# A change to a kernel

A Trainium2 kernel in raw Bass for eight cores. Each change is traced through the code before it is run; then its result is given, and at the end why.

## The inputs

From the reference program:

~~~python
D_MODEL = 1024
BATCH = 8
SEQ = 2048
DEPTH = 2
N_A = max(1, DEPTH // 2)
N_B = DEPTH - N_A
D_CONV = D_MODEL
CONV_K = 3
N_HEADS = 16
HEAD_DIM = D_MODEL // N_HEADS
D_ATTN = N_HEADS * HEAD_DIM
Q_BLOCK = 128
EPS = 1e-6
def setup_inputs(seed: int = 0) -> dict:
    key = jax.random.key(seed)
    ks = jax.random.split(key, 20)
    D = D_MODEL
    nrm = lambda k, shape, s: jax.random.normal(k, shape, jnp.float32) * s
    return {
        "x": nrm(ks[0], (BATCH, SEQ, D), 1.0),
        "c": nrm(ks[1], (BATCH, D), 1.0),
        "a_mod_w": nrm(ks[2], (N_A, D, 3 * D), 0.02),
        "a_mod_b": nrm(ks[3], (N_A, 3 * D), 0.01),
        "a_norm_g": 1.0 + nrm(ks[4], (N_A, D), 0.02),
        "a_w_in": nrm(ks[5], (N_A, D, 4 * D_CONV), D ** -0.5),
        "a_conv_w": nrm(ks[6], (N_A, CONV_K, D_CONV), CONV_K ** -0.5),
        "a_w_out": nrm(ks[7], (N_A, D_CONV, D), D_CONV ** -0.5),
        "kv_mod_w": nrm(ks[8], (D, 2 * D), 0.02),
        "kv_mod_b": nrm(ks[9], (2 * D,), 0.01),
        "kv_norm_g": 1.0 + nrm(ks[10], (D,), 0.02),
        "w_kv": nrm(ks[11], (D, 2 * D_ATTN), D ** -0.5),
        "b_mod_w": nrm(ks[12], (N_B, D, 3 * D), 0.02),
        "b_mod_b": nrm(ks[13], (N_B, 3 * D), 0.01),
        "b_norm_g": 1.0 + nrm(ks[14], (N_B, D), 0.02),
        "b_w_qz": nrm(ks[15], (N_B, D, 2 * D_ATTN), D ** -0.5),
        "b_w_out": nrm(ks[16], (N_B, D_ATTN, D), D_ATTN ** -0.5),
        "final_norm_g": 1.0 + nrm(ks[17], (D,), 0.02),
    }
~~~

## The kernel

This version passes the check below. Parts that the changes do not touch are left out, as marked.

~~~python
import contextlib
import numpy as np
import concourse.bass as bass
import concourse.mybir as mybir
from concourse.bass_utils import run_bass_kernel_spmd
F32 = mybir.dt.float32
BF16 = mybir.dt.bfloat16
AF = mybir.ActivationFunctionType
ALU = mybir.AluOpType
D = 1024
S = 2048
NB = 8
TT = 512
NTT = S // TT
EPS = 1e-6
NSTG = 6
RING = 4096
ARENA = 52336
NX, NL, NZG = 6, 5, 8
NY, NSQ = 14, 4
GMA, GMKV, GMB = 0, 8, 16
GORDER = [1, 2, 3, 0]
CHUNKS = list(range(8, 16)) + list(range(0, 8)) + list(range(16, 64))
REDUCES = {8: 4, 9: 4, 10: 4, 11: 4, 12: 3, 13: 3, 14: 3, 15: 2, 16: 4, 17: 3, 18: 3, 19: 3, 20: 4, 21: 4}
OUTS = {11: (0, 0, 3), 12: (0, 3, 6), 13: (0, 6, 8), 17: (1, 0, 3), 18: (1, 3, 6), 19: (1, 6, 8), 25: (2, 0, 3), 26: (2, 3, 6), 27: (2, 6, 8)}
NORMS = [(0, 0), (1, 0), (2, 0), (3, 0), (0, 1), (1, 1), (2, 1), (3, 1)]
SQUARES = {1: 3, 2: 11, 3: 15, 4: 18, 5: 21, 6: 28}
NORMALIZE = {7: 1, 15: 2, 22: 3}
POOL_NORMALIZE = {22: (4, 0, 3), 23: (4, 3, 6), 24: (4, 6, 8), 25: (5, 0, 3), 26: (5, 3, 6), 27: (5, 6, 8)}
def squares_in(k):
    return [(no, c) for no, k0 in SQUARES.items() for c in {0: (0, 1), 1: (2, 3, 4), 2: (5, 6, 7)}.get(k - k0, ())]
EMAX = 2.0 ** 31
ZMAX = 2.0 ** 60
BIG = 2.0 ** 30
class Task:
    def __init__(self, kind, jh, tt=0, jo=0, nsteps=1, bank=True, free_at=1, after=()):
        self.kind, self.jh, self.tt, self.jo = kind, jh, tt, jo
        self.nsteps, self.bank, self.free_at = nsteps, bank, free_at
        self.after, self.bankno = list(after), 7
        self.bank_free, self.at, self.done = None, {}, False
COUNTS = {
    ("prep", 0): ["prep", "prep"], ("prep", 1): ["b3", "b3", "b3"],
    **{("prep", i): ["fold"] * 2 for i in range(2, 10)},
    ("k", 0): ["pj"], ("q", 0): ["pj"], ("v", 0): ["pj"], ("z", 0): ["pj"],
    ("k", 1): ["kq"], ("q", 1): ["kq"], ("v", 1): ["vev"], ("z", 1): ["ez", "zb"],
    ("z", 2): ["zc"], ("z", 3): ["zl"], ("z", 4): ["zs"], ("z", 5): ["zg"],
    ("out", 0): ["out"], ("out", 1): ["xb"],
    ("fin", 0): ["sq"] * 3, ("fin", 1): ["st"] * 3 + ["sq"] * 3, ("fin", 2): ["st"] * 3 + ["sq"] * 2, ("fin", 3): ["st"] * 2,
    ("fin", 4): ["ln", "rst"], ("fin", 5): ["fx"] * 3, ("fin", 6): ["fx"] * 3, ("fin", 7): ["fx"] * 2,
}
FREED_BY = {"prep": "b3", "k": "kq", "q": "kq", "v": "vev", "z": "zb", "out": "xb", "fin": "ln"}
class Waits:
    def __init__(self, e):
        self.e, self.passed = e, {}
    def wait_ge(self, sem, value):
        if value > self.passed.get(sem.name, 0):
            self.passed[sem.name] = value
            self.e.wait_ge(sem, value)
def make_units():
    return [(jh, qt, b) for jh in range(8) for qt in range(4) for b in range(2 * qt + 1, -1, -1)]
class Plan:
    def __init__(self, units, counts):
        self.units = units
        self.cnt = dict(counts)
        n = len(units)
        self.first, self.early, self.second, self.main = ({s: [] for s in range(-5, n + 2)} for _ in range(4))
        self.front_prep, self.front_after, self.front = [], [], []
        self.queue, self.outs, self.inflight = [], [], []
        self.bank_busy, self.freed = False, None
        self.task, self.chain_of = {}, {}
        self.queue_pair(0, -100)
        self.front_part()
        self.queue_pair(1, -100)
        chain = 0
        for s in range(-5, n + 2):
            self.advance(self.first[s])
            need = []
            if 0 <= s - 1 < n:
                jh, qt, b = units[s - 1]
                need.append(("v", jh, b // 2))
                self.chain_of[s - 1] = chain
                if b == 0:
                    need.append(("z", jh, qt))
            if s + 5 < n:
                jh, qt, b = units[s + 5]
                need += [("k", jh, b // 2), ("q", jh, qt)]
            self.ensure(need, self.first[s])
            if 0 <= s - 1 < n and b_is_last(units[s - 1]):
                self.end_chain(s, *units[s - 1][:2])
                chain += 1
            if self.outs and self.outs[0][0] <= s:
                self.start(self.outs, s, self.early[s])
            self.advance(self.second[s])
            if self.queue and self.queue[0][0] <= s:
                self.start(self.queue, s, self.main[s])
            else:
                self.start(self.outs, s, self.main[s])
        where = self.main[n + 1]
        while self.queue or self.outs or self.inflight:
            self.start(self.outs, 10 ** 6, where)
            self.start(self.queue, 10 ** 6, where)
            self.advance(where)
    def add(self, ready, task):
        self.queue.append([ready, task])
        self.task[(task.kind, task.jh, task.tt)] = task
    def queue_pair(self, jh, ready):
        if jh == 0:
            self.add(ready, Task("prep", 0, nsteps=10))
        for tt in range(NTT):
            self.add(ready, Task("k", jh, tt, nsteps=2, after=[self.task[("prep", jh, 0)]] if tt == 0 else ()))
            self.add(ready, Task("q", jh, tt, nsteps=2))
            self.add(ready, Task("v", jh, tt, nsteps=2))
            self.add(ready, Task("z", jh, tt, nsteps=6))
            if tt == 1 and 0 < jh < 7:
                self.add(ready, Task("prep", jh + 1, nsteps=10))
        if jh + 2 < 8:
            self.add(ready, Task("load", jh + 2, bank=False))
        elif jh == 6:
            self.add(ready, Task("wo", jh, bank=False))
    def front_part(self):
        prep = self.queue.pop(0)[1]
        prep.bankno = 6
        for i in range(prep.nsteps):
            self.step(prep, i, self.front_prep)
        after = self.task[("prep", 1, 0)] = Task("prep", 1, nsteps=10)
        after.bankno, after.bank_free = 6, ("b3", 3)
        for i in range(2):
            self.step(after, i, self.front_after)
        tasks = [t for _, t in self.queue if t.kind in "kqvz"]
        self.queue = [e for e in self.queue if e[1] not in tasks]
        sums = [Task("sum", 0, 3, jo, nsteps=4, bank=False) for jo in range(8)]
        norm = Task("norm", 0, 3, nsteps=3, bank=False)
        freed = {}
        begin = {i: [t] for i, t in enumerate(tasks[:12])}
        begin.update({14 + i: [t] for i, t in enumerate(tasks[12:])})
        for i in range(8):
            begin[i].append(sums[i])
        begin[11].append(norm)
        for i in range(24):
            self.advance(self.front)
            for t in begin.get(i, ()):
                if t.bank:
                    p = tasks.index(t)
                    t.bankno = (128 + p) % 6
                    t.bank_free = ("gemm", 128 + p - 6) if p < 6 else (FREED_BY[tasks[p - 6].kind], tasks[p - 6].at[FREED_BY[tasks[p - 6].kind]])
                self.step(t, 0, self.front)
                self.inflight.append([t, 1])
            if 4 <= i < 20 and i % 2 == 0:
                self.step(after, i // 2, self.front)
        assert not self.inflight and after.done
        self.bank_busy, self.freed = False, None
    def end_chain(self, s, jh, qt):
        if jh == 7:
            outs = [Task("out", jh, qt, jo, nsteps=2) for jo in range(8)]
            self.outs += [[s + 1, t] for t in outs]
            self.outs.append([s + 1, Task("fin", jh, qt, nsteps=8, free_at=4, after=outs)])
        if qt == 3 and jh == 6:
            self.outs.append([s, Task("wok", jh, bank=False)])
        if qt == 3 and jh + 2 < 8:
            self.queue_pair(jh + 2, s)
    def step(self, task, i, where):
        where.append((task, i))
        for name in COUNTS.get((task.kind, i), ()):
            self.cnt[name] = self.cnt.get(name, 0) + 1
            task.at[name] = self.cnt[name]
        if task.bank and i == task.free_at:
            self.freed = (FREED_BY[task.kind], task.at[FREED_BY[task.kind]])
            self.bank_busy = False
        if i == task.nsteps - 1:
            task.done = True
    def advance(self, where):
        for ent in list(self.inflight):
            self.step(ent[0], ent[1], where)
            ent[1] += 1
            if ent[0].done:
                self.inflight.remove(ent)
    def start(self, queue, s, where):
        while queue and queue[0][0] <= s:
            t = queue[0][1]
            if (t.bank and self.bank_busy) or any(not a.done for a in t.after):
                return
            queue.pop(0)
            if t.bank:
                t.bank_free, self.bank_busy = self.freed, True
            self.step(t, 0, where)
            if not t.done:
                self.inflight.append([t, 1])
            if t.bank:
                return
    def ensure(self, keys, where):
        while not all(k in self.task and self.task[k].done for k in keys):
            self.advance(where)
            self.start(self.queue, 10 ** 6, where)
def b_is_last(unit):
    return unit[2] == 0
def build_nc():
    nc = bass.Bass("TRN2", target_bir_lowering=False, dynamic_dma_scratch_size=RING)
    dram = lambda name, shape, kind: nc.dram_tensor(name, shape, F32, kind=kind).ap()
# ... lines 199 to 205 left out
    wBo_d = dram("wBo", [8, 128, D], "ExternalInput")
    out_d = dram("outT", [128, 8, S], "ExternalOutput")
    st = contextlib.ExitStack()
    with st:
        sb = lambda name, shape, dt: st.enter_context(nc.sbuf_tensor(name, shape, dt))
        xT = sb("xT_sb", [128, 8, S], F32)
        xn = sb("xn_sb", [128, NTT, 8, TT], BF16)
        vecs = sb("vecs_sb", [128, 120], F32)
        mod = sb("mod_sb", [128, 64], F32)
        der = sb("der_sb", [128, 24], F32)
        derb = sb("derb_sb", [128, 24], BF16)
        wch = sb("wch_sb", [128, 2, 8, 512], BF16)
        wo = sb("wo_sb", [128, 2, D], BF16)
        cst = sb("cst_sb", [128, 3, 128], BF16)
        scratch = sb("scratch_sb", [128, ARENA], BF16)
        ps = st.enter_context(nc.psum_tensor("ps", [128, 8, 512], F32))
# ... lines 222 to 241 left out
        kT = cb_([2, S], BF16)
# ... lines 243 to 246 left out
        NEG = cb_([1, 128], BF16)[:, 0, :]
# ... lines 248 to 267 left out
        sq = ca([NSQ, TT], BF16)
        rstd = ca([2, TT], F32)
        shbc = ca([8, 128], BF16)
        sqF = wch[:, 1, 0:3, :]
        rstdF = wch[:, 1, 4:8, :].rearrange("p a b -> p (a b)").bitcast(F32).rearrange("p (a b) -> p a b", a=2)
        WCH = lambda k: wch[:, k] if k < 2 else wchX[:, k - 2]
        WO = lambda k: wo[:, k] if k < 2 else woX[:, k - 2]
        buf_of = lambda i: i % NSTG if i < 36 else 4 + i % 2
        nth_of = [sum(buf_of(i2) == buf_of(i) for i2 in range(i + 1)) for i in range(64)]
        def stage(i):
            b = buf_of(i)
            if b < 4:
                return xT[:, 2 * b:2 * b + 2, 3 * TT:]
            return xn[:, 3, 4 * (b - 4):4 * (b - 3), :].rearrange("p a b -> p (a b)").bitcast(F32).rearrange("p (a b) -> p a b", a=2)
        def WOB(k):
            if k < 2:
                return wo[:, k]
            if k < 6:
                return wch[:, 0, 2 * k - 4:2 * k - 2, :].rearrange("p a b -> p (a b)")
            return kT[:, 0, (k - 6) * D:(k - 5) * D]
        U, SL, ONES = cst[:, 0, :], cst[:, 1, :], cst[:, 2, :]
        tl = lambda t: slice(t * TT, (t + 1) * TT)
        sem = lambda name: st.enter_context(nc.semaphore(name))
# ... lines 291 to 295 left out
        s_wob = sem("s_wob")
        s_res = sem("s_res")
        s_cst, s_gate, s_nP, s_zc, s_zg = sem("s_cst"), sem("s_gate"), sem("s_nP"), sem("s_zc"), sem("s_zg")
        s_silc, s_sq, s_ln, s_rst = sem("s_silc"), sem("s_sq"), sem("s_ln"), sem("s_rst")
        s_csb, s_sz, s_bs, s_acc, s_halo, s_carry = (sem("s_" + k) for k in ("csb", "sz", "bs", "acc", "halo", "carry"))
        s_E, s_L, s_P = sem("s_E"), sem("s_L"), sem("s_P")
# ... lines 302 to 305 left out
        s_b3, s_fold, s_vev, s_xb, s_fx = sem("s_b3"), sem("s_fold"), sem("s_vev"), sem("s_xb"), sem("s_fx")
        s_min, s_F, s_T, s_D, s_A, s_oz = (sem("s_" + k) for k in ("min", "F", "T", "D", "A", "oz"))
        s_st, s_prepA, s_g, s_oA = sem("s_st"), sem("s_prepA"), [sem("s_g%d" % g) for g in range(4)], sem("s_oA")
        s_prep, s_pj, s_out = sem("s_prep"), sem("s_pj"), sem("s_out")
        s_qk, s_m1, s_av = sem("s_qk"), sem("s_m1"), sem("s_av")
# ... lines 311 to 313 left out
        plan = Plan(units, {"sq": 64, "st": 64, "ln": 8, "rst": 8})
        c0_of = lambda u: max(0, 256 * (units[u][2] - 2 * units[u][1]))
        first = lambda u: units[u][2] == 2 * units[u][1] + 1
        last = lambda u: units[u][2] == 0
        masked = lambda u: units[u][2] >= 2 * units[u][1]
        gate = lambda jh, qt: zg[:, jh, tl(qt)]
        BG = ps[:, 7, :]
        bank = lambda t: ps[:, t.bankno, :]
        emptied = [s_csb, s_cu, s_sz, s_bs]
        def bank_emptied(w, no):
            if no >= 0:
                w.wait_ge(emptied[no % 4], no // 4 + 1)
        def normalized(w, tt):
            if tt < 2:
                w.wait_ge(s_nP, 8 * (tt + 1))
            else:
                w.wait_ge(s_nB, 8 * (tt - 1))
        def pool(e):
# ... lines 332 to 338 left out
            def load(src, j, dst, sem_w):
                for h in range(2):
                    e.dma_start(out=dst[:, 4 * h:4 * h + 4, :], in_=src[j, :, 4 * h:4 * h + 4, :]).then_inc(sem_w, 16)
# ... lines 342 to 349 left out
            for k in range(32):
# ... lines 351 to 353 left out
                if k in POOL_NORMALIZE:
                    no, c0, c1 = POOL_NORMALIZE[k]
                    tt = NORMS[no][0]
                    w.wait_ge(s_rst, no + 1)
                    w.wait_ge(s_g[3], 8 * (tt + 1))
                    w.wait_ge(s_xa, 8 * (tt + 1))
                    for c in range(c0, c1):
                        e.tensor_tensor(out=xn[:, tt, c, :], in0=xT[:, c, tl(tt)], in1=rstd[:, no % 2, :], op=ALU.mult).then_inc(s_nP, 1)
                if k in (25, 26):
                    w.wait_ge(s_g[3], k)
                    load(wB_d, k - 25, wch[:, k - 25], s_w[k - 25])
            def part(items):
                for t, i in items:
                    if t.kind == "load":
                        buf = t.jh % 2
                        w.wait_ge(s_pj, 16 * (t.jh - 1))
                        load(wB_d, t.jh, wch[:, buf], s_w[buf])
                    elif t.kind == "wo":
                        w.wait_ge(s_pj, 16 * 7)
                        for j in range(2, 6):
                            e.dma_start(out=WOB(j), in_=wBo_d[j]).then_inc(s_wob, 16)
                    elif t.kind == "wok":
                        w.wait_ge(s_qk, 20 * 7)
                        for j in range(6, 8):
                            e.dma_start(out=WOB(j), in_=wBo_d[j]).then_inc(s_wob, 16)
                    elif t.kind == "z" and i == 2:
                        w.wait_ge(s_ez, t.at["ez"])
                        e.tensor_scalar(out=ez, in0=ez, scalar1=ZMAX, scalar2=None, op0=ALU.min).then_inc(s_zc, 1)
                    elif t.kind == "z" and i == 5:
                        w.wait_ge(s_zb, t.at["zb"])
                        w.wait_ge(s_zs, t.at["zs"])
                        e.tensor_tensor(out=gate(t.jh, t.tt), in0=zb, in1=ez, op=ALU.mult).then_inc(s_zg, 1)
            part(plan.front)
            w.wait_ge(s_oA, 32)
# ... lines 388 to 401 left out
        def sync(e):
            w = Waits(e)
            def x_in(t):
                e.dma_start(out=xT[:, :, tl(t)], in_=xT_d[:, :, tl(t)]).then_inc(s_x[t], 16)
# ... lines 406 to 423 left out
                    w.wait_ge(s_red, i - NSTG + 1)
                e.dma_start(out=stage(i), in_=modT_d[CHUNKS[i]].rearrange("p (a b) -> p a b", a=2)).then_inc(s_m[buf_of(i)], 16)
            for s in range(-5, n + 2):
                for t, i in plan.first[s] + plan.second[s] + plan.main[s]:
                    if t.kind == "fin" and i == 7:
                        w.wait_ge(s_fx, t.at["fx"])
                        e.dma_start(out=out_d[:, :, tl(t.tt)], in_=xT[:, :, tl(t.tt)]).then_inc(s_res, 16)
            w.wait_ge(s_res, 16 * NTT)
        def tensor(e):
            w = Waits(e)
            def stats(no, cs, src):
                for c in cs:
                    w.wait_ge(s_sq, 8 * no + c + 1)
                    if c == 0 and no > 0:
                        w.wait_ge(s_ln, no)
                    e.matmul(ps[:, 7, :], lhsT=ONES, rhs=src[:, c % src.shape[1], :], start=(c == 0), stop=(c == 7)).then_inc(s_st, 1)
            def out_a(tt, jo):
                w.wait_ge(s_y, 8 * (tt + 1))
                if tt == 0 and jo == 0:
                    w.wait_ge(s_b4, 8)
                    for j in range(8):
                        w.wait_ge(s_wo[j], 16)
                elif tt == 3 and jo == 0:
                    w.wait_ge(s_b3, 6)
                if 8 * tt + jo > 0:
                    w.wait_ge(s_xa, 8 * tt + jo)
                for j in range(8):
                    i = e.matmul(ps[:, 6, :], lhsT=WO(j)[:, jo * 128:(jo + 1) * 128], rhs=yj[:, (8 * tt + j) % NY, :], start=(j == 0), stop=(j == 7))
                i.then_inc(s_oA, 1)
            def prep_a(j):
                w.wait_ge(s_w[j], 32)
                w.wait_ge(s_der, 2)
                if j > 0:
                    w.wait_ge(s_b4, j)
                for g in range(4):
                    for kc in range(8):
                        i = e.matmul(ps[:, 6, g:g + 1], lhsT=WCH(j)[:, kc, g * 128:(g + 1) * 128], rhs=derb[:, kc:kc + 1],
                                     start=(kc == 0), stop=(kc == 7))
                i.then_inc(s_prepA, 1)
            def bank_free(t):
                if t.kind == "prep" and t.jh == 0:
                    w.wait_ge(s_xa, 24)
                elif t.bank_free is not None and t.bank_free[0] == "gemm":
                    bank_emptied(w, t.bank_free[1])
                elif t.bank_free is not None:
                    w.wait_ge(freed_sem[t.bank_free[0]], t.bank_free[1])
                else:
                    w.wait_ge(s_ln, 8)
            def part(items):
                for t, i in items:
                    buf = t.jh % 2
                    if i == 0 and t.bank:
                        bank_free(t)
                    if t.kind == "prep" and i == 0:
                        w.wait_ge(s_w[buf], 32 * (t.jh // 2 + 2))
                        w.wait_ge(s_der, 14)
                        for g in range(4):
                            for kc in range(8):
                                m = e.matmul(bank(t)[:, g:g + 1], lhsT=wch[:, buf, kc, g * 128:(g + 1) * 128],
                                             rhs=derb[:, (8 if g < 2 else 16) + kc:(8 if g < 2 else 16) + kc + 1],
                                             start=(kc == 0), stop=(kc == 7))
                        m.then_inc(s_prep, 1)
                        for kc in range(8):
                            m = e.matmul(bank(t)[:, 128:256], lhsT=shbc[:, kc, :], rhs=wch[:, buf, kc, 128:256], start=(kc == 0), stop=(kc == 7))
                        m.then_inc(s_prep, 1)
                    elif t.kind in ("k", "q", "z") and i == 0:
                        g = {"k": 0, "q": 2, "z": 3}[t.kind]
                        w.wait_ge(s_fold, 16 * (t.jh + 1))
                        normalized(w, t.tt)
                        for kc in range(8):
                            m = e.matmul(bank(t), lhsT=wch[:, buf, kc, g * 128:(g + 1) * 128], rhs=xn[:, t.tt, kc, :],
                                         start=(kc == 0), stop=(kc == 7))
                        m.then_inc(s_pj, 1)
                    elif t.kind == "v" and i == 0:
                        w.wait_ge(s_fold, 16 * (t.jh + 1))
                        normalized(w, t.tt)
                        for ii in range(4):
                            k0 = (ii // 2) * 256 + ii % 2
                            for kc in range(8):
                                m = e.matmul(bank(t)[:, ii * 128:(ii + 1) * 128], lhsT=xn[:, t.tt, kc, k0:k0 + 255:2],
                                             rhs=wch[:, buf, kc, 128:256], start=(kc == 0), stop=(kc == 7))
                        m.then_inc(s_pj, 1)
                    elif t.kind == "out" and i == 0:
                        w.wait_ge(s_wob, 128)
                        w.wait_ge(s_oz, 4 * 7 + t.tt + 1)
                        for j in range(8):
                            m = e.matmul(bank(t), lhsT=WOB(j)[:, t.jo * 128:(t.jo + 1) * 128], rhs=gate(j, t.tt),
                                         start=(j == 0), stop=(j == 7))
                        m.then_inc(s_out, 1)
                    elif t.kind == "fin" and i in (1, 2, 3):
                        stats(8 + t.tt, {1: (0, 1, 2), 2: (3, 4, 5), 3: (6, 7)}[i], sqF)
                    elif t.kind == "sum" and i == 0:
                        out_a(3, t.jo)
                    elif t.kind == "sum" and i == 3:
                        stats(7, [t.jo], sq)
# ... lines 519 to 551 left out
            for s in range(-5, n + 2):
# ... lines 553 to 585 left out
                if 0 <= u < n:
# ... lines 587 to 599 left out
                    if masked(u):
                        for par in range(2):
                            for hh in range(2):
                                i = e.matmul(ps[:, 2 * par + hh, c0_of(u):c0_of(u) + 256], lhsT=NEG, rhs=mask[:, 1 - par:257 - par], start=False,
                                             stop=True, skip_group_check=True)
                    i.then_inc(s_qk, 1)
        def scalar(e):
            w = Waits(e)
            def squares(no, cs, dst):
                ring = dst.shape[1]
                tt, behind = NORMS[no] if no < 8 else (no - 8, 1)
                for c in cs:
                    if 8 * no + c >= ring:
                        w.wait_ge(s_st, 8 * no + c + 1 - ring if c >= ring else 8 * no)
                    if behind and no < 8:
                        w.wait_ge(s_xa, 8 * tt + c + 1)
                    e.activation(out=dst[:, c % ring, :], in_=xT[:, c, tl(tt)], func=AF.Square).then_inc(s_sq, 1)
            def rsqrt(no, r):
                w.wait_ge(s_st, 8 * (no + 1))
                if 2 <= no < 6:
                    w.wait_ge(s_nA, 8 * (no - 1))
                elif 6 <= no < 8:
                    w.wait_ge(s_nP, 8 * (no - 5))
                e.activation(out=r, in_=BG, func=AF.Ln, scale=1.0 / D, bias=EPS).then_inc(s_ln, 1)
                w.wait_ge(s_ln, no + 1)
                e.activation(out=r, in_=r, func=AF.Exp, scale=-0.5).then_inc(s_rst, 1)
# ... lines 626 to 663 left out
            def part(items):
                for t, i in items:
                    buf = t.jh % 2
                    if t.kind in ("k", "q") and i == 1:
                        g, dst = (0, kT) if t.kind == "k" else (2, qT)
                        w.wait_ge(s_pj, t.at["pj"])
                        w.wait_ge(s_b3, 3 * t.jh + 1)
                        if t.jh >= 2:
                            w.wait_ge(s_qk, 20 * (t.jh - 1))
                        e.activation(out=dst[:, buf, tl(t.tt)], in_=bank(t), func=AF.Identity, bias=bias3[:, buf, g:g + 1],
                                     scale=1.0).then_inc(s_kq, 1)
                    elif t.kind == "z" and i == 1:
                        w.wait_ge(s_pj, t.at["pj"])
                        w.wait_ge(s_b3, 3 * t.jh + 2)
                        if t.at["ez"] > 1:
                            w.wait_ge(s_zg, t.at["ez"] - 1)
                        e.activation(out=ez, in_=bank(t), func=AF.Exp, scale=-1.0, bias=nbz[:, buf, :]).then_inc(s_ez, 1)
                        e.activation(out=zb, in_=bank(t), func=AF.Identity, bias=bias3[:, buf, 3:4], scale=1.0).then_inc(s_zb, 1)
                    elif t.kind == "z" and i == 3:
                        w.wait_ge(s_zc, t.at["zc"])
                        e.activation(out=ez, in_=ez, func=AF.Ln, bias=1.0, scale=1.0).then_inc(s_zl, 1)
                    elif t.kind == "z" and i == 4:
                        w.wait_ge(s_zl, t.at["zl"])
                        e.activation(out=ez, in_=ez, func=AF.Exp, scale=-1.0).then_inc(s_zs, 1)
                    elif t.kind == "sum" and i == 2:
                        squares(7, [t.jo], sq)
                    elif t.kind == "norm" and i == 0:
                        rsqrt(7, rstd[:, 1, :])
                    elif t.kind == "fin":
                        if i == 0:
                            w.wait_ge(s_pj, 128)
                            w.wait_ge(s_xb, 8 * (t.tt + 1))
                            squares(8 + t.tt, (0, 1, 2), sqF)
                        elif i == 1:
                            squares(8 + t.tt, (3, 4, 5), sqF)
                        elif i == 2:
                            squares(8 + t.tt, (6, 7), sqF)
                        elif i == 4:
                            if t.tt >= 2:
                                w.wait_ge(s_fx, 8 * (t.tt - 1))
                            rsqrt(8 + t.tt, rstdF[:, t.tt % 2, :])
            part(plan.front)
            for s in range(-5, n + 2):
                u = s
                if 0 <= u < n:
                    c0 = c0_of(u)
                    w.wait_ge(s_m1, u + 1)
                    if u >= 2:
                        w.wait_ge(s_A, u - 1)
                    e.activation(out=Pb[:, u % 2, :, c0:TT], in_=ps[:, 4:6, c0:TT], func=AF.Exp, scale=-1.0).then_inc(s_P, 1)
                u = s + 1
                if 0 <= u < n:
# ... lines 716 to 721 left out
                if 0 <= u < n:
                    c0 = c0_of(u)
                    w.wait_ge(s_qk, u + 1)
                    if u >= NX:
                        w.wait_ge(s_av, u - NX + 1)
                    e.activation(out=Xb[:, u % NX, :, :, c0:TT].rearrange("p a b c -> p (a b) c"), in_=ps[:, 0:4, c0:TT], func=AF.Exp,
                                 scale=0.125).then_inc(s_E, 1)
                part(plan.second[s])
                part(plan.main[s])
        def vector(e):
            w = Waits(e)
            reduced = [0]
            def reduce_mod(count):
                for i in range(reduced[0], reduced[0] + count):
                    if i == 0:
                        w.wait_ge(s_silc, 1)
                    w.wait_ge(s_m[buf_of(i)], 16 * nth_of[i])
                    e.scalar_tensor_tensor(out=stage(i), in0=stage(i), scalar=1.0, in1=crep.rearrange("p (a b) -> p a b", a=2),
                                           op0=ALU.mult, op1=ALU.mult, accum_out=mod[:, CHUNKS[i]:CHUNKS[i] + 1]).then_inc(s_red, 1)
                reduced[0] += count
            def add_bias(g0, g1):
                w.wait_ge(s_red, reduced[0])
                w.wait_ge(s_v, 16)
                e.tensor_tensor(out=mod[:, 8 * g0:8 * g1], in0=mod[:, 8 * g0:8 * g1], in1=vecs[:, 8 * g0:8 * g1], op=ALU.add).then_inc(s_mod, 1)
            def gmod(dst, scale_col, which):
                e.scalar_tensor_tensor(out=der[:, dst:dst + 8], in0=mod[:, scale_col:scale_col + 8], scalar=1.0,
                                       in1=vecs[:, 64 + 8 * which:72 + 8 * which], op0=ALU.add, op1=ALU.mult).then_inc(s_der, 1)
            def shift16(dst, shift_col):
                e.tensor_copy(out=derb[:, dst:dst + 8], in_=mod[:, shift_col:shift_col + 8]).then_inc(s_der, 1)
            def normalize_a(no, cs):
                tt = NORMS[no][0]
                w.wait_ge(s_rst, no + 1)
                w.wait_ge(s_der, 1)
                for c in cs:
                    e.scalar_tensor_tensor(out=xn[:, tt, c, :], in0=xT[:, c, tl(tt)], scalar=der[:, GMA + c:GMA + c + 1],
                                           in1=rstd[:, no % 2, :], op0=ALU.mult, op1=ALU.mult).then_inc(s_nA, 1)
            def normalize_b(no, cs):
                tt = NORMS[no][0]
                w.wait_ge(s_rst, no + 1)
                w.wait_ge(s_g[3], 8 * (tt + 1))
                w.wait_ge(s_xa, 8 * (tt + 1))
                for c in cs:
                    e.tensor_tensor(out=xn[:, tt, c, :], in0=xT[:, c, tl(tt)], in1=rstd[:, no % 2, :], op=ALU.mult).then_inc(s_nB, 1)
            def add_a(tt, jo):
                w.wait_ge(s_oA, 8 * tt + jo + 1)
                if not tt and not jo:
                    w.wait_ge(s_mod, 3)
                e.scalar_tensor_tensor(out=xT[:, jo, tl(tt)], in0=ps[:, 6, :], scalar=mod[:, 16 + jo:17 + jo],
                                       in1=xT[:, jo, tl(tt)], op0=ALU.mult, op1=ALU.add).then_inc(s_xa, 1)
            def part(items):
                for t, i in items:
                    buf = t.jh % 2
                    if t.kind == "prep" and i == 1:
                        w.wait_ge(s_prep, 2 * t.jh + 2)
                        if t.jh >= 2:
                            w.wait_ge(s_kq, 8 * (t.jh - 1))
                            w.wait_ge(s_zb, 4 * (t.jh - 1))
                            w.wait_ge(s_vev, 4 * (t.jh - 1))
                        e.tensor_copy(out=bias3[:, buf, :], in_=bank(t)[:, 0:4]).then_inc(s_b3, 1)
                        w.wait_ge(s_b3, 3 * t.jh + 1)
                        e.tensor_scalar(out=nbz[:, buf, :], in0=bias3[:, buf, 3:4], scalar1=-1.0, scalar2=None, op0=ALU.mult).then_inc(s_b3, 1)
                        e.tensor_copy(out=vbias[:, buf, :], in_=bank(t)[:, 128:256]).then_inc(s_b3, 1)
                    elif t.kind == "prep" and i >= 2:
                        w.wait_ge(s_prep, 2 * t.jh + 2)
                        kc = i - 2
                        for (c0, c1, gm) in ((0, 256, GMKV), (256, 512, GMB)):
                            e.tensor_scalar(out=wch[:, buf, kc, c0:c1], in0=wch[:, buf, kc, c0:c1], scalar1=der[:, gm + kc:gm + kc + 1],
                                            scalar2=None, op0=ALU.mult).then_inc(s_fold, 1)
                    elif t.kind == "v" and i == 1:
                        w.wait_ge(s_pj, t.at["pj"])
                        w.wait_ge(s_b3, 3 * t.jh + 3)
                        if t.jh >= 2:
                            w.wait_ge(s_av, 20 * (t.jh - 1))
                        e.tensor_tensor(out=Vt[:, buf, 4 * t.tt:4 * t.tt + 4, :], in0=bank(t).rearrange("p (a b) -> p a b", a=4),
                                        in1=vbias[:, buf, None, :].to_broadcast([128, 4, 128]), op=ALU.add).then_inc(s_vev, 1)
                    elif t.kind == "sum" and i == 1:
                        add_a(3, t.jo)
                    elif t.kind == "norm" and i in (1, 2):
                        normalize_b(7, range(4 * i - 4, 4 * i))
                    elif t.kind == "out" and i == 1:
                        w.wait_ge(s_out, t.at["out"])
                        e.scalar_tensor_tensor(out=xT[:, t.jo, tl(t.tt)], in0=bank(t), scalar=mod[:, 56 + t.jo:57 + t.jo],
                                               in1=xT[:, t.jo, tl(t.tt)], op0=ALU.mult, op1=ALU.add).then_inc(s_xb, 1)
                    elif t.kind == "fin" and i in (5, 6, 7):
                        w.wait_ge(s_rst, t.at["rst"])
                        for c in {5: (0, 1, 2), 6: (3, 4, 5), 7: (6, 7)}[i]:
                            w.wait_ge(s_sq, 8 * (9 + t.tt))
                            e.scalar_tensor_tensor(out=xT[:, c, tl(t.tt)], in0=xT[:, c, tl(t.tt)], scalar=vecs[:, 88 + c:89 + c],
                                                   in1=rstdF[:, t.tt % 2, :], op0=ALU.mult, op1=ALU.mult).then_inc(s_fx, 1)
            e.memset(carry, 0.0).then_inc(s_zero, 1)
            reduce_mod(8)
            add_bias(1, 2)
# ... lines 814 to 827 left out
                def between(last=False):
                    if adds:
                        add_a(OUTS[k][0], adds.pop(0))
                    if norm:
                        if NORMALIZE[k] == 3:
                            w.wait_ge(s_red, 64)
                        normalize_a(NORMALIZE[k], norm[:3])
                        del norm[:3]
                    reduce_mod((more + 1) // 2 if last else more // 2)
# ... lines 837 to 884 left out
            for s in range(-5, n + 2):
                u, v = s + 3, s + 2
                if 0 <= u < n:
                    c0 = c0_of(u)
                    X, F = Xb[:, u % NX, :, :, c0:TT], DLb[:, u % NL, :, c0:TT]
# ... lines 890 to 902 left out
                if 0 <= s < n:
                    c0s = c0_of(s)
                    Xs = Xb[:, s % NX, :, :, c0s:TT]
                    w.wait_ge(s_P, s + 1)
                    e.tensor_tensor(out=Xs, in0=Xs, in1=Pb[:, s % 2, None, :, c0s:TT].to_broadcast([128, 2, 2, TT - c0s]),
                                    op=ALU.mult).then_inc(s_A, 1)
                part(plan.second[s])
                part(plan.main[s])
                if 0 <= u < n:
                    w.wait_ge(s_F, u + 1)
                    e.tensor_tensor(out=X[:, 1], in0=X[:, 1], in1=F, op=ALU.mult).then_inc(s_T, 1)
                u = s - 1
                if 0 <= u < n and last(u):
                    jh, qt, b = units[u]
                    w.wait_ge(s_av, u + 1)
                    w.wait_ge(s_zg, 4 * jh + qt + 1)
                    e.tensor_tensor(out=gate(jh, qt), in0=ps[:, 6, :], in1=gate(jh, qt), op=ALU.mult).then_inc(s_oz, 1)
        with nc.Block() as block:
            block.tensor(tensor)
            block.scalar(scalar)
            block.vector(vector)
# ... lines 924 to 932 left out
    vecs = np.zeros((128, 120), np.float32)
# ... lines 934 to 967 left out
~~~

## The check

Each version is built for the chip and then run in the instruction-level simulator with its race detector on. The run must end, and the outputs must be finite and agree with the reference within bounds. A version can fail by a data race, a semaphore race, a deadlock, NaN or inf, wrong values, a read of memory that it has not written, or a refusal by the build. The simulator fills memory that was never written with NaN and refuses most reads of bytes that still belong to an earlier tile. The race detector takes semaphore waits and drains, with what follows from them, as order. Queue order serves between TensorE's matmuls and transposes, except in the row-tile case below; on another engine it does not order a compute instruction's write after an earlier compute instruction's read, whatever the distance. It also counts as data races, when nothing orders them, two engines on one PSUM bank and 32-partition quadrant, reads included; two matmuls from different row tiles of one tiling mode into one bank and quadrant; and two Pool instructions in which different Q7 cores both read or both write the same 16 partitions, the cores being counted from each operand's start partition. A wait on an engine's compute instruction covers its earlier compute instructions. Most reads of SBUF or PSUM bytes last written under another tensor's name are refused, padding included.

## Change 1, to the kernel above

~~~diff
--- before.py
+++ after.py
@@ -37,7 +37,7 @@
         self.kind, self.jh, self.tt, self.jo = kind, jh, tt, jo
         self.nsteps, self.bank, self.free_at = nsteps, bank, free_at
         self.after, self.bankno = list(after), 7
-        self.bank_free, self.at, self.done = None, {}, False
+        self.bank_free, self.at, self.done, self.chain = None, {}, False, 0
 COUNTS = {
     ("prep", 0): ["prep", "prep"], ("prep", 1): ["b3", "b3", "b3"],
     **{("prep", i): ["fold"] * 2 for i in range(2, 10)},
@@ -45,8 +45,8 @@
     ("k", 1): ["kq"], ("q", 1): ["kq"], ("v", 1): ["vev"], ("z", 1): ["ez", "zb"],
     ("z", 2): ["zc"], ("z", 3): ["zl"], ("z", 4): ["zs"], ("z", 5): ["zg"],
     ("out", 0): ["out"], ("out", 1): ["xb"],
-    ("fin", 0): ["sq"] * 3, ("fin", 1): ["st"] * 3 + ["sq"] * 3, ("fin", 2): ["st"] * 3 + ["sq"] * 2, ("fin", 3): ["st"] * 2,
-    ("fin", 4): ["ln", "rst"], ("fin", 5): ["fx"] * 3, ("fin", 6): ["fx"] * 3, ("fin", 7): ["fx"] * 2,
+    ("sq", 0): ["sq"] * 3, ("sq", 1): ["sq"] * 3, ("sq", 2): ["sq"] * 2,
+    ("fin", 0): ["st"] * 8, ("fin", 1): ["ln", "rst"], ("fin", 2): ["fx"] * 3, ("fin", 3): ["fx"] * 3, ("fin", 4): ["fx"] * 2,
 }
 FREED_BY = {"prep": "b3", "k": "kq", "q": "kq", "v": "vev", "z": "zb", "out": "xb", "fin": "ln"}
 class Waits:
@@ -57,7 +57,9 @@
             self.passed[sem.name] = value
             self.e.wait_ge(sem, value)
 def make_units():
-    return [(jh, qt, b) for jh in range(8) for qt in range(4) for b in range(2 * qt + 1, -1, -1)]
+    chains = [(jh, qt) for jh in range(6) for qt in range(4)]
+    chains += [(6, 0), (6, 1), (7, 0), (7, 1), (6, 2), (7, 2), (6, 3), (7, 3)]
+    return [(jh, qt, b) for jh, qt in chains for b in range(2 * qt + 1, -1, -1)]
 class Plan:
     def __init__(self, units, counts):
         self.units = units
@@ -106,16 +108,18 @@
     def queue_pair(self, jh, ready):
         if jh == 0:
             self.add(ready, Task("prep", 0, nsteps=10))
-        for tt in range(NTT):
-            self.add(ready, Task("k", jh, tt, nsteps=2, after=[self.task[("prep", jh, 0)]] if tt == 0 else ()))
-            self.add(ready, Task("q", jh, tt, nsteps=2))
-            self.add(ready, Task("v", jh, tt, nsteps=2))
-            self.add(ready, Task("z", jh, tt, nsteps=6))
-            if tt == 1 and 0 < jh < 7:
+        order = [(kind, tt) for tt in range(NTT) for kind in "kqvz"]
+        if jh == 7:
+            order[:8] = [("k", 0), ("q", 0), ("z", 0), ("k", 1), ("q", 1), ("v", 0), ("z", 1), ("v", 1)]
+        for i, (kind, tt) in enumerate(order):
+            if jh == 7:
+                ready = 116 if kind != "v" else 122
+            self.add(ready, Task(kind, jh, tt, nsteps=6 if kind == "z" else 2, after=[self.task[("prep", jh, 0)]] if i == 0 else ()))
+            if i == 7 and 0 < jh < 7:
                 self.add(ready, Task("prep", jh + 1, nsteps=10))
         if jh + 2 < 8:
             self.add(ready, Task("load", jh + 2, bank=False))
-        elif jh == 6:
+        else:
             self.add(ready, Task("wo", jh, bank=False))
     def front_part(self):
         prep = self.queue.pop(0)[1]
@@ -150,14 +154,16 @@
         assert not self.inflight and after.done
         self.bank_busy, self.freed = False, None
     def end_chain(self, s, jh, qt):
-        if jh == 7:
+        if jh == 7 and qt < 3:
             outs = [Task("out", jh, qt, jo, nsteps=2) for jo in range(8)]
-            self.outs += [[s + 1, t] for t in outs]
-            self.outs.append([s + 1, Task("fin", jh, qt, nsteps=8, free_at=4, after=outs)])
-        if qt == 3 and jh == 6:
-            self.outs.append([s, Task("wok", jh, bank=False)])
-        if qt == 3 and jh + 2 < 8:
+            squares = Task("sq", jh, qt, nsteps=3, bank=False, after=outs)
+            self.outs += [[s + 1, t] for t in outs + [squares, Task("fin", jh, qt, nsteps=5, after=[squares])]]
+            for t in outs:
+                t.chain = self.chain_of[s - 1] + 1
+        if qt == 3 and jh + 2 < 7:
             self.queue_pair(jh + 2, s)
+            if jh == 4:
+                self.queue_pair(7, s)
     def step(self, task, i, where):
         where.append((task, i))
         for name in COUNTS.get((task.kind, i), ()):
@@ -268,8 +274,8 @@
         sq = ca([NSQ, TT], BF16)
         rstd = ca([2, TT], F32)
         shbc = ca([8, 128], BF16)
-        sqF = wch[:, 1, 0:3, :]
-        rstdF = wch[:, 1, 4:8, :].rearrange("p a b -> p (a b)").bitcast(F32).rearrange("p (a b) -> p a b", a=2)
+        sqF = xn[:, 0, :, :]
+        rstdF = xn[:, 1, 0:4, :].rearrange("p a b -> p (a b)").bitcast(F32).rearrange("p (a b) -> p a b", a=2)
         WCH = lambda k: wch[:, k] if k < 2 else wchX[:, k - 2]
         WO = lambda k: wo[:, k] if k < 2 else woX[:, k - 2]
         buf_of = lambda i: i % NSTG if i < 36 else 4 + i % 2
@@ -284,7 +290,7 @@
                 return wo[:, k]
             if k < 6:
                 return wch[:, 0, 2 * k - 4:2 * k - 2, :].rearrange("p a b -> p (a b)")
-            return kT[:, 0, (k - 6) * D:(k - 5) * D]
+            return wch[:, 1, 2 * k - 12:2 * k - 10, :].rearrange("p a b -> p (a b)")
         U, SL, ONES = cst[:, 0, :], cst[:, 1, :], cst[:, 2, :]
         tl = lambda t: slice(t * TT, (t + 1) * TT)
         sem = lambda name: st.enter_context(nc.semaphore(name))
@@ -369,12 +375,8 @@
                         w.wait_ge(s_pj, 16 * (t.jh - 1))
                         load(wB_d, t.jh, wch[:, buf], s_w[buf])
                     elif t.kind == "wo":
-                        w.wait_ge(s_pj, 16 * 7)
-                        for j in range(2, 6):
-                            e.dma_start(out=WOB(j), in_=wBo_d[j]).then_inc(s_wob, 16)
-                    elif t.kind == "wok":
-                        w.wait_ge(s_qk, 20 * 7)
-                        for j in range(6, 8):
+                        w.wait_ge(s_pj, 16 * (t.jh + 1))
+                        for j in (range(2, 6) if t.jh == 6 else range(6, 8)):
                             e.dma_start(out=WOB(j), in_=wBo_d[j]).then_inc(s_wob, 16)
                     elif t.kind == "z" and i == 2:
                         w.wait_ge(s_ez, t.at["ez"])
@@ -424,11 +426,14 @@
                     w.wait_ge(s_red, i - NSTG + 1)
                 e.dma_start(out=stage(i), in_=modT_d[CHUNKS[i]].rearrange("p (a b) -> p a b", a=2)).then_inc(s_m[buf_of(i)], 16)
             for s in range(-5, n + 2):
-                for t, i in plan.first[s] + plan.second[s] + plan.main[s]:
-                    if t.kind == "fin" and i == 7:
+                for t, i in plan.first[s] + plan.early[s] + plan.second[s] + plan.main[s]:
+                    if t.kind == "fin" and i == 4:
                         w.wait_ge(s_fx, t.at["fx"])
                         e.dma_start(out=out_d[:, :, tl(t.tt)], in_=xT[:, :, tl(t.tt)]).then_inc(s_res, 16)
-            w.wait_ge(s_res, 16 * NTT)
+            for c in range(0, 8, 2):
+                w.wait_ge(s_fx, 24 + c + 2)
+                e.dma_start(out=out_d[:, c:c + 2, tl(3)], in_=xT[:, c:c + 2, tl(3)]).then_inc(s_res, 16)
+            w.wait_ge(s_res, 16 * 7)
         def tensor(e):
             w = Waits(e)
             def stats(no, cs, src):
@@ -450,6 +455,10 @@
                 for j in range(8):
                     i = e.matmul(ps[:, 6, :], lhsT=WO(j)[:, jo * 128:(jo + 1) * 128], rhs=yj[:, (8 * tt + j) % NY, :], start=(j == 0), stop=(j == 7))
                 i.then_inc(s_oA, 1)
+            def out_b(dst, tt, jo):
+                for j in range(8):
+                    i = e.matmul(dst, lhsT=WOB(j)[:, jo * 128:(jo + 1) * 128], rhs=gate(j, tt), start=(j == 0), stop=(j == 7))
+                i.then_inc(s_out, 1)
             def prep_a(j):
                 w.wait_ge(s_w[j], 32)
                 w.wait_ge(s_der, 2)
@@ -505,13 +514,10 @@
                         m.then_inc(s_pj, 1)
                     elif t.kind == "out" and i == 0:
                         w.wait_ge(s_wob, 128)
-                        w.wait_ge(s_oz, 4 * 7 + t.tt + 1)
-                        for j in range(8):
-                            m = e.matmul(bank(t), lhsT=WOB(j)[:, t.jo * 128:(t.jo + 1) * 128], rhs=gate(j, t.tt),
-                                         start=(j == 0), stop=(j == 7))
-                        m.then_inc(s_out, 1)
-                    elif t.kind == "fin" and i in (1, 2, 3):
-                        stats(8 + t.tt, {1: (0, 1, 2), 2: (3, 4, 5), 3: (6, 7)}[i], sqF)
+                        w.wait_ge(s_oz, t.chain)
+                        out_b(bank(t), t.tt, t.jo)
+                    elif t.kind == "fin" and i == 0:
+                        stats(8 + t.tt, range(8), sqF)
                     elif t.kind == "sum" and i == 0:
                         out_a(3, t.jo)
                     elif t.kind == "sum" and i == 3:
@@ -603,6 +609,16 @@
                                 i = e.matmul(ps[:, 2 * par + hh, c0_of(u):c0_of(u) + 256], lhsT=NEG, rhs=mask[:, 1 - par:257 - par], start=False,
                                              stop=True, skip_group_check=True)
                     i.then_inc(s_qk, 1)
+            w.wait_ge(s_oz, 32)
+            w.wait_ge(s_E, n)
+            w.wait_ge(s_P, n)
+            for jo in range(8):
+                if jo >= 6:
+                    w.wait_ge(s_xb, 24 + jo - 5)
+                out_b(ps[:, jo % 6, :], 3, jo)
+                if jo >= 2:
+                    stats(11, [jo - 2], sqF)
+            stats(11, [6, 7], sqF)
         def scalar(e):
             w = Waits(e)
             def squares(no, cs, dst):
@@ -689,19 +705,14 @@
                         squares(7, [t.jo], sq)
                     elif t.kind == "norm" and i == 0:
                         rsqrt(7, rstd[:, 1, :])
-                    elif t.kind == "fin":
-                        if i == 0:
-                            w.wait_ge(s_pj, 128)
-                            w.wait_ge(s_xb, 8 * (t.tt + 1))
-                            squares(8 + t.tt, (0, 1, 2), sqF)
-                        elif i == 1:
-                            squares(8 + t.tt, (3, 4, 5), sqF)
-                        elif i == 2:
-                            squares(8 + t.tt, (6, 7), sqF)
-                        elif i == 4:
-                            if t.tt >= 2:
-                                w.wait_ge(s_fx, 8 * (t.tt - 1))
-                            rsqrt(8 + t.tt, rstdF[:, t.tt % 2, :])
+                    elif t.kind == "sq":
+                        w.wait_ge(s_pj, 128)
+                        w.wait_ge(s_xb, 8 * (t.tt + 1))
+                        squares(8 + t.tt, {0: (0, 1, 2), 1: (3, 4, 5), 2: (6, 7)}[i], sqF)
+                    elif t.kind == "fin" and i == 1:
+                        if t.tt >= 2:
+                            w.wait_ge(s_fx, 8 * (t.tt - 1))
+                        rsqrt(8 + t.tt, rstdF[:, t.tt % 2, :])
             part(plan.front)
             for s in range(-5, n + 2):
                 u = s
@@ -728,6 +739,11 @@
                                  scale=0.125).then_inc(s_E, 1)
                 part(plan.second[s])
                 part(plan.main[s])
+            for c in range(8):
+                w.wait_ge(s_xb, 24 + c + 1)
+                squares(11, [c], sqF)
+            w.wait_ge(s_fx, 16)
+            rsqrt(11, rstdF[:, 1, :])
         def vector(e):
             w = Waits(e)
             reduced = [0]
@@ -800,14 +816,18 @@
                         normalize_b(7, range(4 * i - 4, 4 * i))
                     elif t.kind == "out" and i == 1:
                         w.wait_ge(s_out, t.at["out"])
-                        e.scalar_tensor_tensor(out=xT[:, t.jo, tl(t.tt)], in0=bank(t), scalar=mod[:, 56 + t.jo:57 + t.jo],
-                                               in1=xT[:, t.jo, tl(t.tt)], op0=ALU.mult, op1=ALU.add).then_inc(s_xb, 1)
-                    elif t.kind == "fin" and i in (5, 6, 7):
+                        add_b(bank(t), t.tt, t.jo)
+                    elif t.kind == "fin" and i >= 2:
                         w.wait_ge(s_rst, t.at["rst"])
-                        for c in {5: (0, 1, 2), 6: (3, 4, 5), 7: (6, 7)}[i]:
-                            w.wait_ge(s_sq, 8 * (9 + t.tt))
-                            e.scalar_tensor_tensor(out=xT[:, c, tl(t.tt)], in0=xT[:, c, tl(t.tt)], scalar=vecs[:, 88 + c:89 + c],
-                                                   in1=rstdF[:, t.tt % 2, :], op0=ALU.mult, op1=ALU.mult).then_inc(s_fx, 1)
+                        finish_norm(t.tt, {2: (0, 1, 2), 3: (3, 4, 5), 4: (6, 7)}[i])
+            def add_b(src, tt, jo):
+                e.scalar_tensor_tensor(out=xT[:, jo, tl(tt)], in0=src, scalar=mod[:, 56 + jo:57 + jo], in1=xT[:, jo, tl(tt)],
+                                       op0=ALU.mult, op1=ALU.add).then_inc(s_xb, 1)
+            def finish_norm(tt, cs):
+                w.wait_ge(s_sq, 8 * (9 + tt))
+                for c in cs:
+                    e.scalar_tensor_tensor(out=xT[:, c, tl(tt)], in0=xT[:, c, tl(tt)], scalar=vecs[:, 88 + c:89 + c],
+                                           in1=rstdF[:, tt % 2, :], op0=ALU.mult, op1=ALU.mult).then_inc(s_fx, 1)
             e.memset(carry, 0.0).then_inc(s_zero, 1)
             reduce_mod(8)
             add_bias(1, 2)
@@ -917,6 +937,11 @@
                     w.wait_ge(s_av, u + 1)
                     w.wait_ge(s_zg, 4 * jh + qt + 1)
                     e.tensor_tensor(out=gate(jh, qt), in0=ps[:, 6, :], in1=gate(jh, qt), op=ALU.mult).then_inc(s_oz, 1)
+            for jo in range(8):
+                w.wait_ge(s_out, 24 + jo + 1)
+                add_b(ps[:, jo % 6, :], 3, jo)
+            w.wait_ge(s_rst, 12)
+            finish_norm(3, range(8))
         with nc.Block() as block:
             block.tensor(tensor)
             block.scalar(scalar)
~~~

### Trace

1. The hunks in order.
 - `Task` gains `chain`.
 - `COUNTS` splits `fin` into `sq` (3 steps) and `fin` (5 steps).
 - `make_units` interleaves the chains of jh 6 and 7.
 - `queue_pair` reorders the tasks of jh 7, gives them ready times 116/122 and adds a second `wo` for jh 7.
 - `end_chain` makes outs only for qt < 3 and queues jh 7 right after jh 6.
 - `sqF` and `rstdF` move from `wch[:, 1]` to `xn[:, 0]` and `xn[:, 1, 0:4]`.
 - `WOB(6)` and `WOB(7)` move from `kT` to `wch[:, 1]`.
 - Pool: `wok` goes, and `wo` waits `16 * (t.jh + 1)` on `s_pj`.
 - Sync: the early lists are included, and tile 3 is stored in four pieces.
 - Tensor: `out_b`, a wait on `s_oz` by chain, and a tail over banks 0–5 with stats in bank 7.
 - Scalar: `sq`, the new `fin` step, and a tail.
 - Vector: `add_b`, `finish_norm`, and a tail.

2. Unit numbers. A jh has 2+4+6+8 = 20 units, so jh 0–5 fill units 0–119. Then (6,0) is 120–121, (6,1) 122–125, (7,0) 126–127, (7,1) 128–131, (6,2) 132–137, (7,2) 138–143, (6,3) 144–151 and (7,3) 152–159, so n = 160. Does the reuse of the two K/Q/V buffers survive? jh 7 writes `kT[:, 1]` after `w.wait_ge(s_qk, 20 * (t.jh - 1))` = 120. Units 0–119 cover the last reader, jh 5. For jh 6 the value is 100, which covers jh 4. `s_av` for `Vt` has the same values. Those buffers hold.

3. Counts by kind in jh 7. The new order is k0 q0 z0 k1 q1 v0 z1 v1, then kqvz for tt 2 and 3. Within z the order is still tt 0–3, so `s_zg` for (7,0) is 29, and the gate multiply of that chain waits `4 * jh + qt + 1` = 29. The later wait of (6,2) is 27, already met. k/q and v keep their relative orders as well.

4. The chain index: `t.chain = self.chain_of[s - 1] + 1`, set before `chain += 1`. (7,0) is chain 26, so its outs wait `s_oz` ≥ 27, the increment made by its own gate multiply. Three earlier chains of the interleaving do not disturb this, because `s_oz` counts in chain order.

5. The new homes of `sqF` and `rstdF`. Every projection reads `xn`. `sq` waits `w.wait_ge(s_pj, 128)`, which is all 8·16 projections, before scalar writes `xn[:, 0]`. The write of `rstdF` comes later on the same engine, behind that wait. Sizes: 4·512 bf16 are 1024 fp32, hence [2, 512]. Eight chunks of `sqF` make a ring of 8, and `squares` waits for `8 * no` stats at c = 0 when the ring is reused. No overwrite is exposed.

6. The output weights. `WOB` now uses `wo` for k 0–1, `wch[:, 0]` for 2–5 and `wch[:, 1, 0:4]` for 6–7. The last reader of `wch[:, 1]` is the jh 7 projection set. Pool waits `w.wait_ge(s_pj, 16 * (t.jh + 1))`: 112 for jh 6 and 128 for jh 7. The bytes are protected. By the printed DMAs, jh 6 gives 64 and jh 7 gives 32. The loads of k 0–1 are in an unprinted part of `pool`; eight loads of 16 make 128, the value the outs wait for. So `s_wob` reaches 128 only after the jh 7 loads.

7. Who waits for that? Every out has, on tensor, `w.wait_ge(s_wob, 128)` before its first matmul. The question is whether any out stands in tensor's stream before the sixteenth projection of jh 7, because `s_pj` = 128 needs that projection. The plan has to be run by hand.

8. Queue pace: `start` returns after one bank task, and main calls it once per s. jh 5 is queued at s = 80 and takes 17 bank tasks (16 plus prep 6), s = 80–96; its load follows at 97. The last unit of jh 4 is 99, so `end_chain` runs at s = 100 and queues jh 6 and then jh 7. jh 6 with prep 7 takes s = 100–116.
 Can `ensure` hurry the queue? At s it asks k and q of unit s+5, and v and z of unit s-1. For unit 120 at s = 115, k(6,0) was done at 101. For unit 126 at s = 121, k0 and q0 of jh 7 started at 117 and 118. It finds everything done, so it starts nothing extra.

9. jh 7: main[117] pops `wo` (no bank) and then k0. prep 7 began at 108 and is done by about 113, with two advances per s. Then q0 118, z0 119, k1 120, q1 121, v0 122 (ready 122, no delay), z1 123, v1 124, k2 125, q2 126, v2 127, z2 128, k3 129, q3 130, v3 131, z3 132. The second `wo` stands behind z3 in the queue, so it is popped in main[133].

10. Outs: (7,0) ends with unit 127, so `end_chain` runs at s = 128 and gives ready time 129. At s = 129 the first advance steps z2, which frees bank 7. Then `if self.outs and self.outs[0][0] <= s` holds and `self.start(self.outs, s, self.early[s])` puts out jo 0 into early[129]. The projections q3, v3 and z3 come in main[130] to main[132], so they lie after it whatever the unprinted order within one s.

11. Following it: tensor arrives at out jo 0 with at most 125 increments of `s_pj` issued (112 plus 13, if k3 came first; 124 otherwise). It waits for `s_wob` ≥ 128. The missing 32 come from the `wo` of jh 7, where Pool waits `s_pj` ≥ 128. The missing projections are behind the blocked wait in tensor's own stream. The Trainium skill says each engine has its own instruction stream and program counter, synchronised only through semaphores, so nothing else can issue those matmuls. The cycle is closed: tensor waits on Pool's DMA, and Pool waits on tensor.
 In the version before, outs began only after jh 7's last stretch of chains, long after its projections, so the same wait was harmless.

12. The remaining places. In the tail, `out_b` uses banks jo % 6 after `s_E` and `s_P` reach n and `s_oz` reaches 32; jo 6 and 7 wait `s_xb` 25 and 26, so banks 0 and 1 are evacuated. The stats use bank 7 after `s_ln` 11. The stores count 3 + 4 = 7, matching `16 * 7`. `sq` 0 would fall in early[135] after z3, so its `s_pj` wait makes no cycle by itself; the scalar part for early lists is left out.

13. Weighing: the buffer moves are guarded, and no earlier race shows in the printed lines. The wait cycle of step 11 depends only on program order, so it is met on every schedule at s = 129, before the tail is reached. The forecast is a hang.

Verdict before the run: it deadlocks (chance of passing: 4 in 100).

### Result

The version deadlocked.

~~~text
DeadlockException: Deadlock detected!
simulate(): machine quiescent with 5 timeline(s) still parked — deadlock:
  Core 0: PL waits for ACT, ACT waits for PE, PE waits for PL.
  Core 0: PL is stuck at I-12998 (EventSemaphore, just before kernel.py:387): s_zs (Sem152) is 30 and must be >= 31. ACT I-9433 (Activation, kernel.py:703) would add 1, but comes 13 instructions after I-9420, where ACT is stuck; 1 more instruction would add to it.
  Core 0: ACT is stuck at I-9420 (EventSemaphore, just before kernel.py:724): s_m1 (Sem187) is 130 and must be >= 131. PE I-6452 (Matmult, kernel.py:573) would add 1, but comes 15 instructions after I-6437, where PE is stuck; 29 more instructions would add to it.
  Core 0: PE is stuck at I-6437 (EventSemaphore, just before kernel.py:460): s_wob (Sem128) is 96 and must be >= 128. PL I-13003 (DMACopy, kernel.py:380) would add 16, but comes 5 instructions after I-12998, where PL is stuck; 1 more instruction would add to it.
  Core 0: SP is stuck at I-13139 (EventSemaphore, just before kernel.py:432): s_fx (Sem169) is 0 and must be >= 8. DVE I-12339 (TensorScalarPtr, kernel.py:829) would add 1, but comes 111 instructions after I-12228, where DVE is stuck; 31 more instructions would add to it.
  Core 0: DVE is stuck at I-12228 (EventSemaphore, just before kernel.py:824): s_out (Sem185) is 0 and must be >= 1. PE I-6446 (Matmult, kernel.py:460) would add 1, but comes 9 instructions after I-6437, where PE is stuck; 31 more instructions would add to it.
~~~

## Trying a fix

Step 11 found this cycle. PE holds at line 460 with `s_wob` 96 of 128. The missing DMAs (line 380) stand behind PL's stop on `s_zs` 31, which runs through ACT's `s_m1` 131 back to PE. The repair must place every out after the `wo` of jh 7.

~~~diff
--- before.py
+++ after.py
@@ -156,5 +156,5 @@
     def end_chain(self, s, jh, qt):
         if jh == 7 and qt < 3:
-            outs = [Task("out", jh, qt, jo, nsteps=2) for jo in range(8)]
+            outs = [Task("out", jh, qt, jo, nsteps=2, after=[self.task[("wo", jh, 0)]]) for jo in range(8)]
             squares = Task("sq", jh, qt, nsteps=3, bank=False, after=outs)
             self.outs += [[s + 1, t] for t in outs + [squares, Task("fin", jh, qt, nsteps=5, after=[squares])]]
~~~

`wo` of jh 7 is popped in main[133], so the first out lands in early[134], behind z3's matmuls and every earlier `s_m1`. Two outs per s then put the `fin` of tile 2 near s = 150, before n = 160, so the tail's counts hold. New risk: `fin` and the next out wait on ACT's work of the same s; ACT finished s = 129 while PE was held in early[129], which speaks against a cycle. The tail is still unrun. Chance of passing: 87 in 100.

The patched version passed the check.

The run bears out that holding the outs back ends the deadlock and that the tail passes; it was not run on a chip. The patch cures the order in PE's stream. It gives up the overlap of the first outs with jh 7's last projections. "Step 11 found this cycle" is not exact: step 11 found the cycle over `s_pj`, and the reported one closes through `s_zs` and `s_m1`. "must place every out after the `wo`" is too strong: following z3's projection and all that PL awaits before the loads is enough. A later ready time in `end_chain` was another place.

## Why change 1 failed

A wait is safe only if every instruction of the waiting engine that its producer needs, directly or through other engines, stands ahead of the wait in that engine's stream. Before the change, the last weight loads waited `w.wait_ge(s_pj, 16 * 7)` and `w.wait_ge(s_qk, 20 * 7)`, which jh 0–6 supply, and the plan started both loads (s = 117 and 140) before the first out (s = 143). On a chip these are real semaphore waits of independent engines; the hang page of the Trainium skill lists unsatisfiable waits as a cause of hangs, so a chip would hang too.

The trace in hindsight. The forecast was right; steps 10 and 11 decided it.
Step 4, "Three earlier chains": only two chains of the interleaving, (6,0) and (6,1), come before (7,0); the value 27 stands.
Step 11, "Pool waits on tensor": Pool was parked sooner, on a semaphore that ACT must raise; the `s_pj` cycle is a second one behind it.
Step 11, "outs began only after jh 7's last stretch of chains": the old version queued them when (7,0) ended (unit 141, ready 143), with three chains left. Its projections ran at s = 120–135, though no weight load's own wait counted them.
Step 12, "`sq` 0 would fall in early[135]": in the failing version jo 7 takes early[135], and `sq` goes to main[135].
The run settles step 6's assumption about the unprinted k 0–1 loads. No second fault was named, and the patched version showed none.

To carry over. When a change interleaves chains so that consumers start earlier, place each consumer's wait in its engine's stream and check that everything the awaited producer needs from that engine, directly or through other engines, was issued before it.
